# A change to a kernel

A Trainium2 kernel in raw Bass. Each change is traced through the code before it is run; then its result is given, and at the end why.

## The inputs

From the reference program:

~~~python
D_MODEL = 1024
BATCH = 1
SEQ = 256
DEPTH = 2
N_EVEN = (DEPTH + 1) // 2
N_ODD = DEPTH // 2
RMS_EPS = 1e-6
DA_HEADS = 4
DA_HEAD_DIM = 64
DA_V_DIM = 2 * DA_HEAD_DIM
DA_QK_WIDTH = 2 * DA_HEADS * DA_HEAD_DIM
DA_V_WIDTH = DA_HEADS * DA_V_DIM
Q_BLOCK = 128
ROPE_THETA = 500000.0
ROT_DIM = DA_HEAD_DIM // 4
SUBLN_EPS = 1e-5
SC_WIDTH = 512
SC_GROUPS = 8
SC_KERNEL = 3
EVEN_IN_WIDTH = 2 * DA_QK_WIDTH + DA_V_WIDTH + 3 * SC_WIDTH
EVEN_MIX_WIDTH = DA_V_WIDTH + SC_WIDTH
DN_HEADS = 8
DN_HEAD_DIM = 128
DN_WIDTH = DN_HEADS * DN_HEAD_DIM
DN_CONV = 4
DN_CHUNK = 64
ODD_IN_WIDTH = 4 * DN_WIDTH + 2 * DN_HEADS
D_FF = 3584
N_EXPERTS = 8
TOP_K = 2
EXPERT_D_FF = 3584
MOE_BLOCK = 256
PLE_DIM = 256
kernel_name = "hybrid_diffattn_shortconv_gdn_moe_trunk"
~~~

The reference program's inputs, by name, type and shape:

~~~text
x: float32 [1, 256, 1024]
p: float32 [2, 1, 256, 256]
positions: int32 [1, 256]
ln_mix: float32 [2, 1024]
ln_ffn: float32 [2, 1024]
ln_ple: float32 [2, 1024]
ln_final: float32 [1024]
w_in_even: float32 [1, 1024, 3072]
w_out_even: float32 [1, 1024, 1024]
lam_q1: float32 [1, 64]
lam_k1: float32 [1, 64]
lam_q2: float32 [1, 64]
lam_k2: float32 [1, 64]
subln_gain: float32 [1, 128]
conv_w_short: float32 [1, 3, 512]
w_in_odd: float32 [1, 1024, 4112]
conv_w_qkv: float32 [1, 4, 3072]
a_log: float32 [1, 8]
dt_bias: float32 [1, 8]
onorm_gain: float32 [1, 128]
w_out_odd: float32 [1, 1024, 1024]
w1_dense: float32 [1, 1024, 3584]
w3_dense: float32 [1, 1024, 3584]
w2_dense: float32 [1, 3584, 1024]
w_router: float32 [1, 1024, 8]
w1_moe: float32 [1, 8, 1024, 3584]
w3_moe: float32 [1, 8, 1024, 3584]
w2_moe: float32 [1, 8, 3584, 1024]
w_ple_gate: float32 [2, 1024, 1024]
w_ple_proj: float32 [2, 256, 1024]
~~~

## The kernel

This version passes the check below. Parts that the changes do not touch are left out, as marked.

~~~python
import math
from contextlib import ExitStack
import numpy as np
import concourse.bass as bass
from concourse import mybir
F32 = mybir.dt.float32
F32R = mybir.dt.float32r
I32 = mybir.dt.int32
ALU = mybir.AluOpType
ACT = mybir.ActivationFunctionType
AX = mybir.AxisListType.X
P = 128
SEQ = 256
D = 1024
NT = SEQ // P
# ... lines 16 to 19 left out
HEADS_A = 4
# ... lines 21 to 27 left out
HEADS_D = 8
# ... lines 29 to 36 left out
SPLIT = 3
# ... lines 38 to 49 left out
P_QKV_E = 0
P_CONV_E = P_QKV_E + 6
P_OUT_E = P_CONV_E + 6
P_MLP = P_OUT_E + 4
# ... lines 54 to 87 left out
def trunk(nc, a, out):
    ctx = ExitStack()
    with ctx:
        def sb(name, shape, dt=F32):
            return ctx.enter_context(nc.sbuf_tensor(name, shape, dt))
        def sem(name):
            return ctx.enter_context(nc.semaphore(name))
# ... lines 95 to 97 left out
        with ExitStack() as place:
            x_hi, x_lo = (place.enter_context(nc.sbuf_tensor(x, [P, KC * SEQ], F32R)) for x in ("x_hi", "x_lo"))
# ... lines 100 to 129 left out
        oss = sb("oss", [P, NT * HEADS_D])
# ... lines 131 to 150 left out
        ps = ctx.enter_context(nc.psum_tensor("ps", [P, 8, 512], F32))
        def by_chunk(x, n=SEQ):
            return x[:, 0:KC * n].rearrange("p (k s) -> p k s", k=KC)
        xs_hi, xs_lo = by_chunk(x_hi), by_chunk(x_lo)
# ... lines 155 to 167 left out
            def take(self, *dims, dt=F32):
                self.n += 1
                size = int(np.prod(dims))
                v = self.held.enter_context(nc.sbuf_tensor(f"{self.name}{self.n}", [P, size], dt))[:, :]
                if len(dims) == 1:
                    return v
                names = "abcd"[:len(dims)]
                return v.rearrange(f"p ({' '.join(names)}) -> p {' '.join(names)}",
                                   **dict(zip(names[1:], dims[1:])))
# ... lines 177 to 180 left out
        ar = Area("even")
# ... lines 182 to 184 left out
        mix_c = ar.take(4, SEQ)
        cT = ar.take(4, SEQ)
# ... lines 187 to 193 left out
        rows2 = ar.take(P)
        posrow = ar.take(SEQ)
        lamv = ar.take(4, DH)
        lamp = ar.take(2, DH)
        ang = ar.take(NT, HALF_ROT)
        turns = ar.take(NT, HALF_ROT)
        oat = qk[:, 0, :].rearrange("p (t h v) -> p t h v", t=NT, h=HEADS_A)
        osq = qk[:, 1, :].rearrange("p (t h v) -> p t h v", t=NT, h=HEADS_A)
        aTt = cT.rearrange("p (u k) s -> p u k s", u=2)
        ar.close()
        ar = Area("ff")
        sil = ar.take(2, 512)
        gated = ar.take(2, 512)
        g_hi = ar.take(2, 512, dt=F32R)
        g_lo = ar.take(2, 512, dt=F32R)
        sgm = hn
        ptmp = ar.take(2, 512)
# ... lines 211 to 243 left out
        ar = Area("odd")
# ... lines 245 to 248 left out
        def and_in(first, x, at, names, **dims):
            return first, x[:, at:at + HEADS_D * P].rearrange(names, **dims)
        LT = and_in(ar.take(HEADS_D, P), second_hi, 0, "p (h s) -> p h s", h=HEADS_D)
        X = and_in(ar.take(HEADS_D, P), second_hi, 1024, "p (h s) -> p h s", h=HEADS_D)
# ... lines 253 to 268 left out
        raw_in = [sem(f"raw_in{i}") for i in range(RAW)]
        hi_rdy, lo_rdy = sem("hi_rdy"), sem("lo_rdy")
        piece_used = sem("piece_used")
        small_hi, small_lo = sem("small_hi"), sem("small_lo")
        mix_hi, mix_lo = sem("mix_hi"), sem("mix_lo")
        x_in = [sem(f"x_in{t}") for t in range(NT)]
        id_in, rows_in, out_done = sem("id_in"), sem("rows_in"), sem("out_done")
        small_in = sem("small_in")
        p_in, gfin_in = sem("p_in"), sem("gfin_in")
        dve_link, act_link, pool_link = sem("dve_link"), sem("act_link"), sem("pool_link")
        h_ready = sem("h_ready")
        n_std, n_hn, n_ps, n_hi, n_lo = (sem(x) for x in ("n_std", "n_hn", "n_ps", "n_hi", "n_lo"))
        eps_set, st_ps, st_sb = sem("eps_set"), sem("st_ps"), sem("st_sb")
        ang_rdy, cs_rdy, lam_dot, lam_exp = sem("ang_rdy"), sem("cs_rdy"), sem("lam_dot"), sem("lam_exp")
        qkv_sb, v_sb, c_sb, xb_used, rope_done, mix_conv = (sem(x) for x in (
            "qkv_sb", "v_sb", "c_sb", "xb_used", "rope_done", "mix_conv"))
# ... lines 285 to 292 stand in the diff
            "ba_ps", "ba_neg", "ba_exp", "ba_ln", "g_rdy", "cum_ps", "cum_sb", "dcy_rdy"))
        q_pad, cv_done, cv_silu, z_sb, pad_zero = (sem(x) for x in (
            "q_pad", "cv_done", "cv_silu", "z_sb", "pad_zero"))
        l2_sq, l2_ps, l2_sd, l2_fac, l2_bc, l2_done = (sem(x) for x in (
            "l2_sq", "l2_ps", "l2_sd", "l2_fac", "l2_bc", "l2_done"))
        kv_ps, k_sb, vb_sb = sem("kv_ps"), sem("k_sb"), sem("vb_sb")
        rc_ps, dd_rdy, dec_exp, dec_rdy, br_ps, kb_rdy, lt_ps, lt_sb, at_ps, at_sb = (sem(x) for x in (
            "rc_ps", "dd_rdy", "dec_exp", "dec_rdy", "br_ps", "kb_rdy", "lt_ps", "lt_sb", "at_ps", "at_sb"))
        bt_rdy, x1_rdy, x1_ps, x1_sb, p_ps, p_sb, x_ps, x_sb = (sem(x) for x in (
            "bt_rdy", "x1_rdy", "x1_ps", "x1_sb", "p_ps", "p_sb", "x_ps", "x_sb"))
        ksc_rdy, w_ps, w_sb, u_ps, u_sb, od_ps, od_sb, s_ps, s_sb, qg_ps, qg_exp, qg_rdy = (
            sem(x) for x in ("ksc_rdy", "w_ps", "w_sb", "u_ps", "u_sb", "od_ps", "od_sb", "s_ps",
                             "s_sb", "qg_ps", "qg_exp", "qg_rdy"))
        od_sum = sem("od_sum")
        od_ss, od_sd, od_nrm, odT_ps, odT_hi, odT_lo = (sem(x) for x in (
            "od_ss", "od_sd", "od_nrm", "odT_ps", "odT_hi", "odT_lo"))
        lg_ps, lg_max, lg_exp, mk_rdy, rk_ps, tab_rdy = (sem(x) for x in (
            "lg_ps", "lg_max", "lg_exp", "mk_rdy", "rk_ps", "tab_rdy"))
        m_sel, m_xg_ps, m_xhi, m_xlo, m_sT_ps, m_sT = (sem(x) for x in (
            "m_sel", "m_xg_ps", "m_xhi", "m_xlo", "m_sT_ps", "m_sT"))
        m_silu, m_gated, m_gTps, m_ghi, m_glo, m_ysb, m_sc, m_add = (sem(x) for x in (
            "m_silu", "m_gated", "m_gTps", "m_ghi", "m_glo", "m_ysb", "m_sc", "m_add"))
        gffn_in, m_hn, m_hhi, m_hlo, m_y0, m_yhi = (sem(x) for x in ("gffn_in", "m_hn", "m_hhi", "m_hlo", "m_y0", "m_yhi"))
        f_out = sem("f_out")
# ... lines 317 to 322 stand in the diff
            return w.rearrange("(k p) n -> p k n", p=P)[:, :, j * SEQ:(j + 1) * SEQ]
        def part_rows(w, j):
            return w.rearrange("(k p) n -> p k n", p=P)[:, 2 * j:2 * j + 2, :]
        def split_of(n, width):
            return tuple(w[:, n % SPLIT, :].rearrange("p (k n) -> p k n", n=width) for w in (w_hi, w_lo))
        wie, woe, wio, woo = a["w_in_even"][0], a["w_out_even"][0], a["w_in_odd"][0], a["w_out_odd"][0]
        gate_w = [[part_k(a["w_ple_gate"][i], j, half) for j in range(2) for half in range(2)] for i in range(2)]
        proj_w = [[a["w_ple_proj"][i].rearrange("(k p) n -> p k n", p=P)[:, c:c + 1, :] for c in range(2)]
# ... lines 331 to 337 stand in the diff
        static += proj_w[0] + gate_w[0]
        static += [part_n(wio, j) for j in range(12)]
        static += [part_k(wio, j, half) for j in (6, 7) for half in range(2)]
        static += [part_k(woo, j, half) for j in range(2) for half in range(2)]
        assert len(static) == P_MOE
        block = ctx.enter_context(nc.Block())
        @block.sync
        def _(sp):
# ... lines 346 to 375 left out
            for n, src in enumerate(static):
                if n == 3:
                    for dst, at in small:
                        sp.dma_start(dst, at, allow_slow_non_contiguous=True).then_inc(small_in, 16)
# ... lines 380 to 410 left out
        def _(pe):
            def split_wait(n):
                pe.wait_ge(lo_rdy, n + 1)
            def product(acc, lhs, rhs, first, final):
                (lh, ll), (rh, rl) = lhs, rhs
                pe.matmul(acc, lh, rh, start=first, stop=False)
                pe.matmul(acc, lh, rl, start=False, stop=False)
                return pe.matmul(acc, ll, rh, start=False, stop=final)
# ... lines 419 to 425 stand in the diff
                        if t == 0:
# ... lines 427 to 433 stand in the diff
                for c in range(2):
                    for k in range(KC):
                        if c == 0:
                            first(norm, k)
                        last = product(ps[:, bank, c * SEQ:(c + 1) * SEQ],
                                       (wh[:, k, c * P:(c + 1) * P], wl[:, k, c * P:(c + 1) * P]),
                                       (xs_hi[:, k, :], xs_lo[:, k, :]), k == 0, k == KC - 1)
                last.then_inc(piece_used, 1)
            def both_tokens_out(banks, n, norm=None):
                for half in range(2):
                    split_wait(n + half)
                    tokens_out(banks, (xs_hi, xs_lo), n + half, half, norm=norm)
# ... lines 446 to 449 left out
            def norm_x(n):
                for t in range(NT):
                    pe.wait_ge(n_hn, NT * n + t + 1)
                    for k in range(KC):
                        at = (k % 2) * SEQ + t * P
                        last = pe.transpose(ps[:, N_BANK[n] + k // 2, at:at + P], hn[:, t, k * P:(k + 1) * P], ident)
# ... lines 456 to 459 left out
            pe.transpose(ps[:, 4, 0:62], rows1[0:62, :], ident[0:62, 0:62])
            pe.transpose(ps[:, 4, 128:224], rows2[0:96, :], ident[0:96, 0:96]).then_inc(st_ps, 1)
            norm_x(0)
            pe.wait_ge(st_sb, 2)
# ... lines 464 to 472 stand in the diff
                for c in (2 * b, 2 * b + 1):
                    for t in range(NT):
                        at = (c % 2) * SEQ + t * P
                        last = pe.transpose(ps[:, 4 + b, at:at + P], qk[:, t, c * P:(c + 1) * P], ident)
                last.then_inc(qkT_ps, 1)
            def scores(hd):
                for m in range(2):
                    for t in range(NT):
                        last = pe.matmul(ps[:, 2 * (hd % 2) + m, t * SEQ:(t + 1) * SEQ],
                                         qkT[DH * m:DH * (m + 1), hd, t * P:(t + 1) * P],
                                         qkT[DH * m:DH * (m + 1), 4 + hd, :], start=True, stop=True)
# ... lines 484 to 499 stand in the diff
                    pe.wait_ge(aT_sb, hd)
                for kt in range(NT):
                    for t in range(NT):
                        at = kt * SEQ + t * P
                        last = pe.transpose(ps[:, 4, at:at + P], adf[:, hd % 2, t, kt * P:(kt + 1) * P], ident)
                last.then_inc(aT_ps, 1)
# ... lines 506 to 512 stand in the diff
                for t in range(NT):
                    for kt in range(NT):
                        last = pe.matmul(ps[:, 5, t * P:(t + 1) * P],
# ... lines 516 to 521 stand in the diff
                    for t in range(NT):
# ... lines 523 to 531 stand in the diff
                for c in range(2):
                    for t in range(NT):
                        last = pe.transpose(ps[:, 1, c * SEQ + t * P:c * SEQ + (t + 1) * P],
                                            p_tok[:, t, c * P:(c + 1) * P], ident)
                last.then_inc(pT_ps, 1)
            def hidden(m, s, norm=None):
                split_wait(MLP_AT[m, s])
                channels_out(2 * (s % 2) + m, MLP_AT[m, s], norm=norm)
            hidden(0, 0, norm=1)
            hidden(1, 0)
            for s in range(HALF_FJ):
# ... lines 543 to 546 left out
                split_wait(n)
# ... lines 548 to 551 left out
                for c in range(2):
                    for t in range(NT):
                        at = c * SEQ + t * P
                        for half in range(2):
                            cut = slice(half * 512, (half + 1) * 512)
                            last = product(ps[:, 4 + 2 * t + half, :],
                                           (g_hi[:, s % 2, at:at + P], g_lo[:, s % 2, at:at + P]),
                                           (wh[:, c, cut], wl[:, c, cut]),
                                           s == 0 and c == 0, s == HALF_FJ - 1 and c == 1)
                last.then_inc(piece_used, 1)
            def embed(i, wait_piece, wait_h=None):
                pe.wait_ge(pT_lo, i + 1)
                for c in range(2):
# ... lines 565 to 574 left out
                    last.then_inc(piece_used, 1)
                norm_x(2 + 3 * i)
                pe.wait_ge(n_lo, KC * (2 + 3 * i) + 2)
                for j in range(2):
                    for half in range(2):
                        wait_piece(2 + 2 * j + half)
                        tokens_out((4 + 2 * j, 5 + 2 * j), (xs_hi, xs_lo), P_GATE_E * (1 - i) + 2 * i + 2 * j + half,
                                   half, norm=2 + 3 * i if j == 0 else None)
            embed(0, lambda i: split_wait(P_PROJ_E + i))
            norm_x(3)
            pe.wait_ge(small_lo, 2)
            def small_product(norm, bank, width, wh, wl, done):
                for t in range(NT):
                    for k in range(KC):
                        if t == 0:
                            first(norm, k)
                        tok = slice(t * P, (t + 1) * P)
                        last = product(ps[:, bank, t * width:(t + 1) * width], (xs_hi[:, k, tok], xs_lo[:, k, tok]),
# ... lines 593 to 595 left out
            def l2_sum(g):
                pe.wait_ge(l2_sq, g + 1)
                squares = bt[0][:, g % 2].rearrange("p a b -> p (a b)")
                for c in range(2):
                    for t in range(NT):
                        at = t * 8 + (2 * g + c) % 8
                        last = pe.matmul(ps[:, 4 + g // 4, at:at + 1], squares[:, c * SEQ + t * P:c * SEQ + (t + 1) * P],
# ... lines 603 to 615 left out
            for n in range(12):
                split_wait(P_QKV_O + n)
# ... lines 618 to 621 left out
                channels_out(n % 4, P_QKV_O + n)
# ... lines 623 to 636 left out
            both_tokens_out((4, 5), P_Z)
            l2_spread(1)
            pe.wait_ge(cum_sb, 1)
            both_tokens_out((6, 7), P_Z + 2)
# ... lines 641 to 767 left out
            for t in range(NT):
                pe.wait_ge(od_nrm, t + 1)
                for hd in range(HEADS_D):
                    at = (hd % 2) * SEQ + t * P
                    last = pe.transpose(ps[:, hd // 2, at:at + P], AT[:, t, hd, :], ident)
# ... lines 773 to 775 left out
            for j in range(2):
                both_tokens_out((4 + 2 * j, 5 + 2 * j), P_OUT_O + 2 * j)
# ... lines 778 to 809 left out
            with pe.Fori(0, nblk) as b:
                def ready(i):
                    pe.wait_ge(lo_rdy, b * PER_BLOCK + (P_MOE + i + 1))
                def up(m, j):
                    for half in range(2):
                        i = MOE_AT[m, j, half]
                        ready(i)
                        tokens_out((2 * (j % 2) + m,), (xg_hi, xg_lo), i, half, 1)
# ... lines 818 to 828 left out
                for j in range(FJ):
# ... lines 830 to 840 left out
                    for part in range(2):
# ... lines 842 to 844 left out
                        for half in range(2):
                            for c in range(2):
                                at = (2 * part + c) * P
                                cut = slice(half * 512, (half + 1) * 512)
                                last = product(ps[:, 4 + half, :],
                                               (g_hi[:, j % 2, at:at + P], g_lo[:, j % 2, at:at + P]),
# ... lines 851 to 854 left out
                        last.then_inc(piece_used, 1)
# ... lines 856 to 861 left out
        def _(act):
            count = [0]
            def link(ins):
                count[0] += 1
                ins.then_inc(act_link, 1)
                act.wait_ge(act_link, count[0])
            def split(n, used, landed):
                act.wait_ge(raw_in[n % RAW], landed)
                if used is not None:
                    act.wait_ge(piece_used, used)
                act.activation(w_hi[:, n % SPLIT, :], raw[:, n % RAW, :], ACT.Copy).then_inc(hi_rdy, 1)
            ahead = [0]
            def splits(upto):
                while ahead[0] <= upto:
                    n = ahead[0]
                    if n in (P_PROJ_E, P_PROJ_E + 1):
                        act.wait_ge(raw_in[n % RAW], 16 * (n // RAW + 1))
                        act.wait_ge(piece_used, n - SPLIT + 1)
                        act.activation(w_hi[:, n % SPLIT, 0:D], raw[:, n % RAW, 0:D], ACT.Copy).then_inc(hi_rdy, 1)
                    else:
                        split(n, n - SPLIT + 1 if n >= SPLIT else None, 16 * (n // RAW + 1))
                    ahead[0] += 1
            def load_table(f):
                link(act.activation(table, eps6[:, 0:1], f))
            def norm_std(n, h_wait):
                load_table(ACT.Sqrt)
                for t in range(NT):
                    h_wait(t)
                    link(act.activation(hn[:, t, :], h[:, t, :], ACT.Square, accum_out=ssq[:, n, t:t + 1]))
# ... lines 891 to 894 left out
            def norm_hi(n):
                for k in range(KC):
                    act.wait_ge(n_ps, 4 * n + k // 2 + 1)
                    act.activation(xs_hi[:, k, :], ps[:, N_BANK[n] + k // 2, (k % 2) * SEQ:(k % 2 + 1) * SEQ], ACT.Copy,
# ... lines 899 to 909 left out
            for n in range(2):
                splits(P_QKV_E + 2 * n + 3)
                act.wait_ge(piece_used, P_QKV_E + 2 * n + 2)
                for t in range(NT):
                    act.activation(qk[:, t, n * 512:(n + 1) * 512], ps[:, 4 + 2 * n + t, :], ACT.Copy).then_inc(qkv_sb, 1)
            splits(P_QKV_E + 7)
            act.wait_ge(piece_used, P_QKV_E + 6)
            for t in range(NT):
                act.activation(vt[:, t, :], ps[:, t, :], ACT.Copy).then_inc(v_sb, 1)
# ... lines 919 to 958 stand in the diff
                               ACT.Copy, scale=gT[:, G_SUB:G_SUB + 1]).then_inc(mix_hi, 1)
            splits(P_OUT_E + 5)
            act.wait_ge(h_ready, H_AT[1][0])
            act.dma_start(p_tok[:, :, :], a["p"][0, 0].rearrange("(t p) d -> p t d", p=P)).then_inc(p_in, 16)
# ... lines 963 to 965 left out
            for s in range(HALF_FJ):
                splits(MLP_AT[0, s] + 2)
                act.wait_ge(piece_used, MLP_AT[0, s] + 1)
# ... lines 969 to 971 left out
                act.activation(g_hi[:, s % 2, :], gated[:, s % 2, :], ACT.Copy).then_inc(gated_hi, 1)
            def p_first(i):
                act.wait_ge(pT_ps, i + 1)
                act.activation(p_hi, ps[:, 1, :].rearrange("p (c s) -> p c s", c=2), ACT.Copy).then_inc(pT_hi, 1)
# ... lines 976 to 987 left out
            embed(0, lambda i: splits(P_PROJ_E + i), lambda i: act.wait_ge(piece_used, P_PROJ_E + i))
# ... lines 989 to 997 left out
            def square(g):
                if g >= 2:
                    act.wait_ge(l2_ps, g - 1)
                act.activation(bt[0][:, g % 2].rearrange("p a b -> p (a b)"),
                               qkvT[:, 2 * g:2 * g + 2, :].rearrange("p a b -> p (a b)"), ACT.Square).then_inc(l2_sq, 1)
# ... lines 1003 to 1009 left out
            def silu_z(j):
                splits(P_Z + 2 * j + 3)
                act.wait_ge(piece_used, P_Z + 2 * j + 2)
                for t in range(NT):
                    act.activation(zs[:, t, j * 512:(j + 1) * 512], ps[:, 4 + 2 * j + t, :], ACT.Silu).then_inc(z_sb, 1)
            for n in range(6):
# ... lines 1016 to 1019 left out
                for m in range(2):
                    i = P_QKV_O + 2 * n + m
                    splits(i + 2)
                    act.wait_ge(piece_used, i + 1)
# ... lines 1024 to 1026 left out
                    act.activation(upo[:, n % 2, 2 * m:2 * m + 2, DN_TAPS - 1:], pair, ACT.Copy).then_inc(q_pad, 1)
# ... lines 1028 to 1044 left out
            for t in range(NT):
                for b in range(2):
                    act.wait_ge(kv_ps, 4 * t + 2 + b + 1)
                    act.activation(ktok[:, t, 4 * b:4 * b + 4, :], ps[:, 4 * t + b, :].rearrange(
                        "p (c s) -> p c s", c=4), ACT.Copy).then_inc(k_sb, 1)
            def head_squares(t):
                act.wait_ge(od_sb, 2 * t + 2)
                act.activation(odq[:, t, :, :], AT[:, t, :, :], ACT.Square).then_inc(od_ss, 1)
            def head_roots(t):
                act.wait_ge(od_sum, t + 1)
                act.activation(osd[:, 8 * t:8 * t + 8], oss[:, 8 * t:8 * t + 8], ACT.Sqrt, scale=1.0 / P,
# ... lines 1056 to 1062 left out
            for t in range(NT):
                for g in range(2):
                    act.wait_ge(x1_ps, 2 * t + g + 1)
                    act.activation(X[t][:, 4 * g:4 * g + 4, :], out_of(2 * t + g), ACT.Copy).then_inc(x1_sb, 1)
            for l in range(1, LEVELS):
                for t in range(NT):
                    for g in range(2):
                        act.wait_ge(p_ps, at_level(l, t, g))
                        act.activation(pm[t][:, g], out_of(2 * t + g), ACT.Copy).then_inc(p_sb, 1)
            for g in range(2):
                act.wait_ge(u_ps, g + 1)
                act.activation(un[0][:, 4 * g:4 * g + 4, :], out_of(g), ACT.Copy).then_inc(u_sb, 1)
            for g in range(2):
                act.wait_ge(w_ps, g + 1)
                act.activation(nwT[:, 4 * g:4 * g + 4, :], out_of(6 + g), ACT.Copy, scale=-1.0).then_inc(w_sb, 1)
            for g in range(2):
                act.wait_ge(s_ps, g + 1)
                act.activation(S1[:, 4 * g:4 * g + 4, :], out_of(4 + g), ACT.Copy).then_inc(s_sb, 1)
# ... lines 1081 to 1085 left out
            for g in range(2):
                act.wait_ge(u_ps, 2 + g + 1)
                act.activation(un[1][:, 4 * g:4 * g + 4, :], out_of(6 + g), ACT.Copy).then_inc(u_sb, 1)
# ... lines 1089 to 1092 left out
            for b in range(4):
                act.wait_ge(odT_ps, b + 1)
                act.activation(xs_hi[:, 2 * b:2 * b + 2, :], ps[:, b, :].rearrange("p (c s) -> p c s", c=2), ACT.Copy,
# ... lines 1096 to 1103 left out
            for t in range(NT):
                act.wait_ge(m_hn, t + 1)
                act.activation(hn_hi[:, t, :], hn[:, t, :], ACT.Copy).then_inc(m_hhi, 1)
# ... lines 1107 to 1110 left out
            def tokens_hi(done):
                for q in range(2):
                    act.wait_ge(m_xg_ps, done + (q + 1))
                    act.activation(xg_hi[:, 4 * q:4 * q + 4, :], ps[:, 6 + q, :].rearrange("p (c s) -> p c s", c=4),
                                   ACT.Copy).then_inc(m_xhi, 1)
# ... lines 1116 to 1118 left out
            with act.Fori(0, nblk) as b:
                at = [SPLIT]
                def pieces(upto):
                    while at[0] <= upto:
                        i = at[0]
                        split(i, b * PER_BLOCK + (P_MOE + i - SPLIT + 1),
                              b * (16 * PER_BLOCK // RAW) + 16 * ((P_MOE + i) // RAW + 1))
                        at[0] += 1
                def silu_of(j):
                    i = MOE_AT[0, j, 1]
                    pieces(i + 2)
                    act.wait_ge(piece_used, b * PER_BLOCK + (P_MOE + i + 1))
# ... lines 1131 to 1134 left out
                act.activation(gslot, ps[:, 6, SEQ:SEQ + 1], ACT.Copy)
                act.activation(selT, ps[:, 6, 0:SEQ], ACT.Copy).then_inc(m_sT, 1)
                for j in range(FJ):
# ... lines 1138 to 1142 left out
                    act.activation(g_hi[:, j % 2, :], ps[:, 2 * (j % 2), :], ACT.Copy).then_inc(m_ghi, 1)
# ... lines 1144 to 1146 left out
                for half in range(2):
                    if half == 0:
                        act.wait_ge(m_y0, b + 1)
                    else:
                        act.wait_ge(piece_used, b * PER_BLOCK + (P_MOE + PER_BLOCK))
                    act.activation(y_hi[:, half * 512:(half + 1) * 512], ps[:, 4 + half, :], ACT.Copy,
# ... lines 1153 to 1157 left out
            def tail_pieces(upto):
                while tail[0] <= min(upto, 5):
# ... lines 1160 to 1162 left out
                    act.wait_ge(piece_used, nblk * PER_BLOCK + (P_MOE + i - SPLIT + 1))
                    act.activation(w_hi[:, i % SPLIT, 0:width], raw[:, i % RAW, 0:width], ACT.Copy).then_inc(hi_rdy, 1)
                    tail[0] += 1
            embed(1, tail_pieces, lambda i: act.wait_ge(piece_used, nblk * PER_BLOCK + (P_MOE + i)))
# ... lines 1167 to 1183 left out
        def _(dve):
            count = [0]
            def link(ins):
                count[0] += 1
                ins.then_inc(dve_link, 1)
                dve.wait_ge(dve_link, count[0])
            def split(n, hi_count, width=PIECE):
                dve.wait_ge(hi_rdy, hi_count)
                dve.tensor_tensor(w_lo[:, n % SPLIT, 0:width], raw[:, n % RAW, 0:width],
                                  w_hi[:, n % SPLIT, 0:width].bitcast(F32), ALU.subtract).then_inc(lo_rdy, 1)
            ahead = [0]
            def splits(upto):
                while ahead[0] <= upto:
                    n = ahead[0]
                    split(n, n + 1, D if n in (P_PROJ_E, P_PROJ_E + 1) else PIECE)
                    ahead[0] += 1
# ... lines 1200 to 1207 left out
            def norm_lo(n):
                for k in range(KC):
                    dve.wait_ge(n_hi, KC * n + 2 * (k // 2) + 2)
                    dve.scalar_tensor_tensor(xs_lo[:, k, :], ps[:, N_BANK[n] + k // 2, (k % 2) * SEQ:(k % 2 + 1) * SEQ],
                                             gT[:, GAIN_AT[n] + k:GAIN_AT[n] + k + 1], xs_hi[:, k, :].bitcast(F32),
                                             ALU.mult, ALU.subtract).then_inc(n_lo, 1)
# ... lines 1214 to 1229 left out
            link(dve.tensor_scalar(turns, ang, 1.0 / (2 * math.pi), 12582912.0, ALU.mult, ALU.add))
            link(dve.tensor_scalar(turns, turns, 12582912.0, None, ALU.subtract))
            for part in TWO_PI:
                link(dve.scalar_tensor_tensor(ang, turns, -part, ang, ALU.mult, ALU.add))
            link(dve.tensor_scalar(cs[:, 1], ang, math.pi - 1e-6, -(math.pi - 1e-6), ALU.min, ALU.max))
            link(dve.scalar_tensor_tensor(ang, cs[:, 1], -1.0, cs[:, 1], ALU.mult, ALU.max))
            dve.tensor_scalar(cs[:, 0], ang, -1.0, math.pi / 2, ALU.mult, ALU.add).then_inc(ang_rdy, 1)
# ... lines 1237 to 1241 left out
            dve.tensor_reduce(lamd[:, :], lamp[:, :, :], AX, ALU.add).then_inc(lam_dot, 1)
            dve.wait_ge(lam_exp, 1)
            link(dve.scalar_tensor_tensor(nlam[:, :], lame[:, 1:2], LAM0, lame[:, 0:1], ALU.subtract, ALU.subtract))
            splits(P_QKV_E + 5)
            dve.wait_ge(cs_rdy, 1)
            for t in range(NT):
# ... lines 1248 to 1254 left out
                link(dve.tensor_tensor(rt[:, 3], x1, sin, ALU.mult))
                dve.tensor_tensor(x1, rt[:, 0], rt[:, 1], ALU.subtract)
                link(dve.tensor_tensor(x2, rt[:, 2], rt[:, 3], ALU.add))
                dve.engine_nop().then_inc(rope_done, 1)
                splits(P_QKV_E + 6 + t)
# ... lines 1260 to 1274 stand in the diff
                    for m in range(4):
                        tap = gT[:, G_CW + 4 * j + m:G_CW + 4 * j + m + 1]
                        src = upad[:, m, j:j + SEQ]
                        if j == 0:
                            last = dve.tensor_scalar(mix_c[:, m, :], src, tap, None, ALU.mult)
# ... lines 1280 to 1290 stand in the diff
                    dve.tensor_tensor(sm[:, hd % 2, 2 * m:2 * m + 2, :], ps[:, 2 * (hd % 2) + m, :].rearrange(
                        "p (t s) -> p t s", t=NT), maskb, ALU.add).then_inc(sm_read, 1)
# ... lines 1293 to 1305 stand in the diff
                link(dve.tensor_scalar(erc[:, u, 2:4], erc[:, u, 2:4], nlam[:, 0:1], None, ALU.mult))
                if hd >= 2:
                    dve.wait_ge(aT_ps, hd - 1)
                for t in range(NT):
                    last = dve.tensor_scalar(adf[:, u, t, :], sm[:, u, t, :], erc[:, u, t:t + 1], None, ALU.mult)
                link(last)
                for t in range(NT):
                    last = dve.scalar_tensor_tensor(adf[:, u, t, :], sm[:, u, 2 + t, :], erc[:, u, 2 + t:3 + t],
# ... lines 1314 to 1355 stand in the diff
            norm_hn(1)
            splits(P_MLP + 2)
            norm_lo(1)
            for s in range(HALF_FJ):
                splits(MLP_AT[1, s] + 2)
                dve.wait_ge(piece_used, MLP_AT[1, s] + 1)
# ... lines 1362 to 1364 left out
                dve.tensor_tensor(g_lo[:, s % 2, :], gated[:, s % 2, :], g_hi[:, s % 2, :].bitcast(F32),
                                  ALU.subtract).then_inc(gated_lo, 1)
            def p_second(i):
                dve.wait_ge(pT_hi, i + 1)
                dve.tensor_tensor(p_lo, ps[:, 1, :].rearrange("p (c s) -> p c s", c=2), p_hi.bitcast(F32),
                                  ALU.subtract).then_inc(pT_lo, 1)
            p_second(0)
            splits(P_PROJ_E + 1)
            dve.wait_ge(piece_used, P_PROJ_E)
# ... lines 1374 to 1390 left out
            embed(0, lambda i: splits(P_PROJ_E + i), lambda i: dve.wait_ge(piece_used, P_PROJ_E + i))
# ... lines 1392 to 1398 left out
            link(dve.tensor_tensor(ba[:, :, 8:16], ba[:, :, 8:16], over(dtb[:, :], NT), ALU.add))
# ... lines 1400 to 1402 left out
            link(dve.tensor_scalar(yexp[:, :, 0:8], yexp[:, :, 0:8], 1.0, None, ALU.add))
            dve.reciprocal(beta[:, :, :], yexp[:, :, 0:8])
            link(dve.scalar_tensor_tensor(gdec[:, :, :], ba[:, :, 8:16], 0.0, yln[:, :, :], ALU.max, ALU.add))
            dve.scalar_tensor_tensor(gdec[:, :, :], gdec[:, :, :], -1.0, over(ealog[:, :], NT), ALU.mult, ALU.mult).then_inc(g_rdy, 1)
            def conv(n):
# ... lines 1408 to 1410 left out
                for j in range(DN_TAPS):
                    for m in range(4):
# ... lines 1413 to 1417 left out
                        else:
                            last = dve.scalar_tensor_tensor(qkvT[:, ch, :], src, tap, qkvT[:, ch, :], ALU.mult, ALU.add)
# ... lines 1420 to 1430 left out
            for n in range(6):
                if n == 3:
# ... lines 1433 to 1435 left out
                    dve.tensor_tensor(dcy[:, :, 1, :], cum[:, :, 1, :], cum[:, :, 0, :], ALU.subtract).then_inc(cum_sb, 1)
# ... lines 1437 to 1455 left out
            def head_scale(t):
                dve.wait_ge(od_ss, t + 1)
                dve.tensor_reduce(oss[:, 8 * t:8 * t + 8], odq[:, t], AX, ALU.add).then_inc(od_sum, 1)
# ... lines 1459 to 1466 left out
            for t in range(NT):
                for g in range(2):
                    dve.wait_ge(rc_ps, 2 * t + g + 1)
                    for c in range(4):
                        hd = 4 * g + c
                        last = dve.tensor_scalar(AT[:, t, hd, :], ps[:, g, c * P:(c + 1) * P],
                                                 cum[:, t, 0, hd:hd + 1], 0.0, ALU.subtract, ALU.min)
# ... lines 1474 to 1477 left out
            for t in range(NT):
# ... lines 1479 to 1488 left out
                for g in range(2):
                    dve.wait_ge(bt_rdy, u + g + 1)
                    dve.tensor_tensor(XT[:, t, 4 * g:4 * g + 4, :], over(ident, 4), bt[t][:, g], ALU.subtract).then_inc(x1_rdy, 1)
            dve.wait_ge(k_sb, 4)
            for l in range(1, LEVELS):
                for t in range(NT):
# ... lines 1495 to 1498 left out
                    for g in range(2):
# ... lines 1500 to 1505 left out
                        if l < LEVELS - 1:
                            dve.wait_ge(x1_sb, 2 * t + g + 1)
                            dve.tensor_tensor(X[t][:, heads, :], X[t][:, heads, :], out_of(4 + g), ALU.subtract)
                        dve.tensor_tensor(XT[:, t, heads, :], XT[:, t, heads, :], out_of(6 + g),
                                          ALU.subtract).then_inc(x_sb, 1)
# ... lines 1511 to 1524 left out
            for b in range(4):
                dve.wait_ge(odT_hi, b + 1)
                dve.scalar_tensor_tensor(xs_lo[:, 2 * b:2 * b + 2, :], ps[:, b, :].rearrange("p (c s) -> p c s", c=2),
                                         gT[:, G_ON:G_ON + 1], xs_hi[:, 2 * b:2 * b + 2, :].bitcast(F32),
                                         ALU.mult, ALU.subtract).then_inc(odT_lo, 1)
# ... lines 1530 to 1533 left out
            for j in range(2):
                splits(P_OUT_O + 2 * j + 3)
                dve.wait_ge(piece_used, P_OUT_O + 2 * j + 2)
# ... lines 1537 to 1543 left out
            def tokens_lo(done):
                for q in range(2):
                    dve.wait_ge(m_xhi, done + (q + 1))
                    dve.tensor_tensor(xg_lo[:, 4 * q:4 * q + 4, :], ps[:, 6 + q, :].rearrange("p (c s) -> p c s", c=4),
                                      xg_hi[:, 4 * q:4 * q + 4, :].bitcast(F32), ALU.subtract).then_inc(m_xlo, 1)
# ... lines 1549 to 1555 left out
            for t in range(NT):
                dve.wait_ge(m_hhi, t + 1)
                dve.tensor_tensor(hn_lo[:, t, :], hn[:, t, :], hn_hi[:, t, :].bitcast(F32), ALU.subtract).then_inc(m_hlo, 1)
            dve.wait_ge(lg_ps, 1)
            link(dve.tensor_copy(r_l, ps[:, 4, 0:NT * NE].rearrange("p (t e) -> p t e", t=NT)))
            link(dve.tensor_reduce(r_mx, r_l, AX, ALU.max))
# ... lines 1562 to 1568 left out
            link(dve.tensor_tensor(r_gt, r_gt, r_eq, ALU.add))
            link(dve.tensor_reduce(r_rank, r_gt.rearrange("p t (e f) -> p t e f", e=NE), AX, ALU.add))
# ... lines 1571 to 1574 left out
            link(dve.tensor_reduce(r_s, r_e, AX, ALU.add))
# ... lines 1576 to 1583 left out
            link(dve.tensor_scalar(posb[:, :, 0:NE], r_im, -1.0, None, ALU.add))
# ... lines 1585 to 1588 left out
            link(dve.tensor_reduce(r_ord, w3, AX, ALU.add))
# ... lines 1590 to 1616 left out
            with dve.Fori(0, nblk) as b:
                at = [SPLIT]
# ... lines 1619 to 1624 left out
                for j in range(FJ):
                    i = MOE_AT[1, j, 1]
                    pieces(i + 2)
                    dve.wait_ge(piece_used, b * PER_BLOCK + (P_MOE + i + 1))
# ... lines 1629 to 1639 left out
                    dve.tensor_tensor(g_lo[:, j % 2, :], ps[:, 2 * (j % 2), :], g_hi[:, j % 2, :].bitcast(F32),
                                      ALU.subtract).then_inc(m_glo, 1)
                tokens_lo(b * 2 + 2)
                pieces(PER_BLOCK + 1)
                for half in range(2):
                    cut = slice(half * 512, (half + 1) * 512)
                    dve.wait_ge(m_yhi, b * 2 + (half + 1))
                    dve.scalar_tensor_tensor(y_lo[:, cut], ps[:, 4 + half, :], gslot[:, 0:1], y_hi[:, cut].bitcast(F32),
                                             ALU.mult, ALU.subtract).then_inc(m_ysb, 1)
# ... lines 1649 to 1658 left out
            embed(1, tail_pieces, lambda i: dve.wait_ge(piece_used, nblk * PER_BLOCK + (P_MOE + i)))
# ... lines 1660 to 1681 left out
~~~

## The check

Each version is built for the chip and then run in the instruction-level simulator with its race detector on. The run must end, and the outputs must be finite and agree with the reference within bounds. A version can fail by a data race, a semaphore race, a deadlock, NaN or inf, wrong values, a read of memory that it has not written, or a refusal by the build. The simulator fills memory that was never written with NaN and refuses most reads of bytes that still belong to an earlier tile.

## Change 1, to the kernel above

~~~diff
--- before.py
+++ after.py
@@ -285,8 +285,9 @@
         qkT_ps, qkT_sb = sem("qkT_ps"), sem("qkT_sb")
         sc_ps, sm_read, sm_rdy, ex_done, a_done = (sem(x) for x in (
             "sc_ps", "sm_read", "sm_rdy", "ex_done", "a_done"))
-        aT_ps, aT_sb, av_ps, o_sb, o_ss, o_sd, o_nrm, oT_ps = (sem(x) for x in (
-            "aT_ps", "aT_sb", "av_ps", "o_sb", "o_ss", "o_sd", "o_nrm", "oT_ps"))
+        aT_ps, aT_sb, av_ps, o_sb, o_sd, o_nrm, oT_ps = (sem(x) for x in (
+            "aT_ps", "aT_sb", "av_ps", "o_sb", "o_sd", "o_nrm", "oT_ps"))
+        sc_hi, sc_lo = sem("sc_hi"), sem("sc_lo")
         silu_sb, gated_sb, gated_hi, gated_lo = sem("silu_sb"), sem("gated_sb"), sem("gated_hi"), sem("gated_lo")
         pT_ps, pT_hi, pT_lo, sgm_sb = sem("pT_ps"), sem("pT_hi"), sem("pT_lo"), sem("sgm_sb")
         ba_ps, ba_neg, ba_exp, ba_ln, g_rdy, cum_ps, cum_sb, dcy_rdy = (sem(x) for x in (
@@ -317,6 +318,7 @@
         H_AT = {1: (3, 4), 2: (6, 8), 3: (11, 12), 4: (15, 16), 6: (19, 20)}
         H_MOE = (3, 4)
         N_BANK = (0, 4, 4, 4, 0, 4)
+        CONV_BANK = (2, 6, 7, 6, 7, 6)
         def part_k(w, j, half):
             return w.rearrange("(k p) n -> p k n", p=P)[:, 4 * half:4 * half + 4, j * 512:(j + 1) * 512]
         def part_n(w, j):
@@ -331,7 +333,7 @@
                   for i in range(2)]
         static = [part_k(wie, j, half) for j in range(3) for half in range(2)]
         static += [part_n(wie, 2 * j + half) for j in (4, 5, 3) for half in range(2)]
-        static += [part_k(woe, j, half) for j in range(2) for half in range(2)]
+        static += [part_k(woe, j, half) for half in (1, 0) for j in range(2)]
         for m, j in MLP_ORDER:
             w = a[("w1_dense", "w3_dense", "w2_dense")[m]][0]
             static.append(part_n(w, j) if m < 2 else part_rows(w, j))
@@ -419,7 +421,7 @@
             def first(norm, k):
                 if norm is not None:
                     pe.wait_ge(n_lo, KC * norm + k + 1)
-            def tokens_out(banks, x, n, half, tiles=NT, norm=None):
+            def tokens_out(banks, x, n, half, tiles=NT, norm=None, opening=0):
                 wh, wl = split_of(n, 512)
                 for t in range(tiles):
                     for k in range(4):
@@ -427,7 +429,7 @@
                             first(norm, 4 * half + k)
                         xk = tuple(v[:, 4 * half + k, t * P:(t + 1) * P] for v in x)
                         last = product(ps[:, banks[t], :], xk, (wh[:, k, :], wl[:, k, :]),
-                                       half == 0 and k == 0, half == 1 and k == 3)
+                                       half == opening and k == 0, half == 1 - opening and k == 3)
                 last.then_inc(piece_used, 1)
             def channels_out(bank, n, norm=None):
                 wh, wl = split_of(n, SEQ)
@@ -464,9 +466,6 @@
             both_tokens_out((4, 5), P_QKV_E, norm=0)
             both_tokens_out((6, 7), P_QKV_E + 2)
             both_tokens_out((0, 1), P_QKV_E + 4)
-            for m in range(2):
-                split_wait(P_CONV_E + m)
-                channels_out(2 + m, P_CONV_E + m)
             pe.wait_ge(rope_done, NT)
             pe.wait_ge(qkv_sb, 4)
             for b in range(4):
@@ -484,16 +483,25 @@
                 last.then_inc(sc_ps, 1)
             def conv_piece(i):
                 split_wait(P_CONV_E + i)
+                if i == 1:
+                    pe.wait_ge(qkT_sb, 4)
+                if i == 3:
+                    pe.wait_ge(c_sb, 2)
                 if i >= 4:
                     pe.wait_ge(xb_used, i - 3)
-                channels_out(6 + i % 2, P_CONV_E + i)
+                channels_out(CONV_BANK[i], P_CONV_E + i)
+            def mix_out(j, half):
+                n = P_OUT_E + 2 * (1 - half) + j
+                split_wait(n)
+                tokens_out((2 * j, 2 * j + 1), (xs_hi, xs_lo), n, half, opening=1)
+            conv_piece(0)
             pe.wait_ge(qkT_sb, 4)
             pe.wait_ge(v_sb, 2)
             scores(0)
+            conv_piece(1)
+            pe.wait_ge(c_sb, 1)
+            scores(1)
             conv_piece(2)
-            pe.wait_ge(c_sb, 2)
-            scores(1)
-            conv_piece(3)
             for hd in range(HEADS_A):
                 pe.wait_ge(a_done, hd + 1)
                 if hd >= 1:
@@ -506,7 +514,8 @@
                 if hd + 2 < HEADS_A:
                     pe.wait_ge(sm_read, 2 * (hd + 1))
                     scores(hd + 2)
-                    conv_piece(4 + hd)
+                if hd + 3 < 6:
+                    conv_piece(3 + hd)
                 pe.wait_ge(aT_sb, hd + 1)
                 if hd >= 1:
                     pe.wait_ge(o_sb, hd)
@@ -516,6 +525,10 @@
                                          aTt[:, hd % 2, kt, t * P:(t + 1) * P],
                                          vt[:, kt, hd * P:(hd + 1) * P], start=(kt == 0), stop=(kt == NT - 1))
                 last.then_inc(av_ps, 1)
+            pe.wait_ge(sm_read, 2 * HEADS_A)
+            pe.wait_ge(sc_lo, 2)
+            mix_out(0, 1)
+            mix_out(1, 1)
             pe.wait_ge(o_nrm, 1)
             for b in range(2):
                 for hd in (2 * b, 2 * b + 1):
@@ -523,9 +536,9 @@
                         at = (hd % 2) * SEQ + t * P
                         last = pe.transpose(ps[:, 4 + b, at:at + P], oat[:, t, hd, :], ident)
                 last.then_inc(oT_ps, 1)
-            pe.wait_ge(mix_lo, 3)
-            for j in range(2):
-                both_tokens_out((2 * j, 2 * j + 1), P_OUT_E + 2 * j)
+            pe.wait_ge(mix_lo, 2)
+            mix_out(0, 0)
+            mix_out(1, 0)
             norm_x(1)
             def turn_p(i):
                 pe.wait_ge(p_in, 16 * (i + 1))
@@ -919,40 +932,63 @@
             act.wait_ge(small_in, SMALL_IN)
             act.activation(wba_hi[:, :, :], wba[:, :, :], ACT.Copy).then_inc(small_hi, 1)
             act.activation(wrt_hi[:, :, :], wrt[:, :, :], ACT.Copy).then_inc(small_hi, 1)
-            for m in range(2):
-                splits(P_CONV_E + m + 2)
-                act.wait_ge(piece_used, P_CONV_E + m + 1)
-                act.activation(cT[:, 2 * m:2 * m + 2, :], ps[:, 2 + m, :].rearrange("p (c s) -> p c s", c=2),
-                               ACT.Copy).then_inc(c_sb, 1)
             for b in range(2):
                 act.wait_ge(qkT_ps, b + 1)
                 act.activation(qkT[:, 2 * b:2 * b + 2, :], ps[:, 4 + b, :].rearrange("p (c s) -> p c s", c=2),
                                ACT.Copy).then_inc(qkT_sb, 1)
+            splits(P_CONV_E + 2)
+            def c_first(m):
+                act.wait_ge(piece_used, P_CONV_E + m + 1)
+                act.activation(cT[:, 2 * m:2 * m + 2, :], ps[:, CONV_BANK[m], :].rearrange("p (c s) -> p c s", c=2),
+                               ACT.Copy).then_inc(c_sb, 1)
             def exps(hd):
                 act.wait_ge(sm_rdy, hd + 1)
                 for i in range(4):
                     last = act.activation(sm[:, hd % 2, i, :], sm[:, hd % 2, i, :], ACT.Exp, scale=DH ** -0.5,
                                           bias=nb[:, hd % 2, i:i + 1], accum_out=esum[:, hd % 2, i:i + 1])
                 last.then_inc(ex_done, 1)
-            splits(P_CONV_E + 4)
-            exps(0)
-            splits(P_CONV_E + 5)
-            for hd in range(HEADS_A):
-                if hd + 1 < HEADS_A:
-                    exps(hd + 1)
+            def probs_in(hd):
                 act.wait_ge(aT_ps, hd + 1)
                 if hd >= 2:
                     act.wait_ge(av_ps, hd - 1)
                 act.activation(aTt[:, hd % 2, :, :], ps[:, 4, :].rearrange("p (k s) -> p k s", k=NT),
                                ACT.Copy).then_inc(aT_sb, 1)
-                if hd == 1:
-                    splits(P_OUT_E)
+            def heads_in(hd):
+                act.wait_ge(av_ps, hd + 1)
+                act.activation(oat[:, :, hd, :], ps[:, 5, 0:SEQ].rearrange("p (t v) -> p t v", t=NT), ACT.Copy)
+                for t in range(NT):
+                    at = t * HEADS_A + hd
+                    last = act.activation(osq[:, t, hd, :], ps[:, 5, t * P:(t + 1) * P], ACT.Square,
+                                          accum_out=oss[:, at:at + 1])
+                last.then_inc(o_sb, 1)
+            def sc_first(m):
+                act.wait_ge(mix_conv, 2 * m + 2)
+                act.activation(xs_hi[:, 4 + 2 * m:6 + 2 * m, :], mix_c[:, 2 * m:2 * m + 2, :], ACT.Copy).then_inc(sc_hi, 1)
+            c_first(0)
+            splits(P_CONV_E + 3)
+            exps(0)
+            c_first(1)
+            splits(P_CONV_E + 4)
+            exps(1)
+            probs_in(0)
+            splits(P_CONV_E + 5)
+            heads_in(0)
+            exps(2)
+            probs_in(1)
+            splits(P_OUT_E)
+            heads_in(1)
+            exps(3)
+            probs_in(2)
+            splits(P_OUT_E + 1)
+            heads_in(2)
             load_table(ACT.Sqrt)
-            act.wait_ge(o_ss, 1)
+            probs_in(3)
+            sc_first(0)
+            sc_first(1)
+            heads_in(3)
+            act.wait_ge(o_sb, HEADS_A)
             act.activation(osd[:, 0:8], oss[:, 0:8], ACT.Sqrt, scale=1.0 / P, bias=eps5[:, 0:1]).then_inc(o_sd, 1)
-            splits(P_OUT_E + 1)
-            act.wait_ge(mix_conv, 4)
-            act.activation(xs_hi[:, 4:8, :], mix_c, ACT.Copy).then_inc(mix_hi, 1)
+            splits(P_OUT_E + 2)
             for b in range(2):
                 act.wait_ge(oT_ps, b + 1)
                 act.activation(xs_hi[:, 2 * b:2 * b + 2, :], ps[:, 4 + b, :].rearrange("p (c s) -> p c s", c=2),
@@ -1260,15 +1296,15 @@
             dve.wait_ge(small_hi, 2)
             dve.tensor_tensor(wba_lo[:, :, :], wba[:, :, :], wba_hi[:, :, :].bitcast(F32), ALU.subtract).then_inc(small_lo, 1)
             dve.tensor_tensor(wrt_lo[:, :, :], wrt[:, :, :], wrt_hi[:, :, :].bitcast(F32), ALU.subtract).then_inc(small_lo, 1)
-            splits(P_CONV_E + 3)
             for b in range(2, 4):
                 dve.wait_ge(qkT_ps, b + 1)
                 dve.tensor_copy(qkT[:, 2 * b:2 * b + 2, :], ps[:, 4 + b, :].rearrange("p (c s) -> p c s", c=2)).then_inc(qkT_sb, 1)
+            splits(P_CONV_E + 2)
             def gate_in(m):
                 dve.wait_ge(c_sb, m + 1)
                 dve.wait_ge(piece_used, P_CONV_E + 2 + m + 1)
                 dve.tensor_tensor(upad[:, 2 * m:2 * m + 2, SC_TAPS - 1:], cT[:, 2 * m:2 * m + 2, :],
-                                  ps[:, 6 + m, :].rearrange("p (c s) -> p c s", c=2), ALU.mult).then_inc(xb_used, 1)
+                                  ps[:, CONV_BANK[2 + m], :].rearrange("p (c s) -> p c s", c=2), ALU.mult).then_inc(xb_used, 1)
             def taps():
                 dve.wait_ge(xb_used, 2)
                 for j in range(SC_TAPS):
@@ -1280,11 +1316,15 @@
                         else:
                             last = dve.scalar_tensor_tensor(mix_c[:, m, :], src, tap, mix_c[:, m, :], ALU.mult, ALU.add)
                     link(last)
-            def gate_out():
-                dve.wait_ge(piece_used, P_CONV_E + 6)
-                for m in range(4):
-                    dve.tensor_tensor(mix_c[:, m, :], mix_c[:, m, :],
-                                      ps[:, 6 + m // 2, (m % 2) * SEQ:(m % 2 + 1) * SEQ], ALU.mult).then_inc(mix_conv, 1)
+            def gate_out(m):
+                dve.wait_ge(piece_used, P_CONV_E + 4 + m + 1)
+                for c in range(2):
+                    dve.tensor_tensor(mix_c[:, 2 * m + c, :], mix_c[:, 2 * m + c, :],
+                                      ps[:, CONV_BANK[4 + m], c * SEQ:(c + 1) * SEQ], ALU.mult).then_inc(mix_conv, 1)
+            def sc_second(m):
+                dve.wait_ge(sc_hi, m + 1)
+                dve.tensor_tensor(xs_lo[:, 4 + 2 * m:6 + 2 * m, :], mix_c[:, 2 * m:2 * m + 2, :],
+                                  xs_hi[:, 4 + 2 * m:6 + 2 * m, :].bitcast(F32), ALU.subtract).then_inc(sc_lo, 1)
             def masked(hd):
                 dve.wait_ge(sc_ps, hd + 1)
                 for m in range(2):
@@ -1293,13 +1333,7 @@
                 dve.wait_ge(sm_read, 2 * (hd + 1))
                 link(dve.tensor_reduce(mx[:, hd % 2, :], sm[:, hd % 2], AX, ALU.max))
                 dve.tensor_scalar(nb[:, hd % 2, :], mx[:, hd % 2, :], -(DH ** -0.5), None, ALU.mult).then_inc(sm_rdy, 1)
-            masked(0)
-            splits(P_CONV_E + 4)
-            for hd in range(HEADS_A):
-                if hd + 1 < HEADS_A:
-                    masked(hd + 1)
-                if hd < 2:
-                    gate_in(hd)
+            def mixed(hd):
                 u = hd % 2
                 dve.wait_ge(ex_done, hd + 1)
                 link(dve.reciprocal(erc[:, u, :], esum[:, u, :]))
@@ -1314,42 +1348,42 @@
                                                     adf[:, u, t, :], ALU.mult, ALU.add)
                 last.then_inc(a_done, 1)
                 dve.wait_ge(a_done, hd + 1)
-                if hd >= 1:
-                    dve.wait_ge(av_ps, hd)
-                    dve.tensor_copy(oat[:, :, hd - 1, :], ps[:, 5, 0:SEQ].rearrange(
-                        "p (t v) -> p t v", t=NT)).then_inc(o_sb, 1)
-                if hd == 0:
-                    splits(P_CONV_E + 5)
-                if hd == 1:
-                    splits(P_OUT_E)
-                if hd == 3:
-                    taps()
-            dve.wait_ge(av_ps, HEADS_A)
-            dve.tensor_copy(oat[:, :, HEADS_A - 1, :], ps[:, 5, 0:SEQ].rearrange(
-                "p (t v) -> p t v", t=NT)).then_inc(o_sb, 1)
-            dve.wait_ge(o_sb, HEADS_A)
+            masked(0)
+            splits(P_CONV_E + 3)
+            mixed(0)
+            masked(1)
+            splits(P_CONV_E + 4)
+            gate_in(0)
+            mixed(1)
+            masked(2)
+            splits(P_CONV_E + 5)
+            gate_in(1)
+            mixed(2)
+            masked(3)
+            taps()
+            splits(P_OUT_E)
+            mixed(3)
+            gate_out(0)
+            splits(P_OUT_E + 1)
+            gate_out(1)
+            for m in range(2):
+                sc_second(m)
             o3 = oat.rearrange("p t h v -> p (t h) v")
-            q3 = osq.rearrange("p t h v -> p (t h) v")
-            link(dve.tensor_tensor(q3, o3, o3, ALU.mult))
-            dve.tensor_reduce(oss[:, 0:8], q3, AX, ALU.add).then_inc(o_ss, 1)
-            gate_out()
             dve.wait_ge(o_sd, 1)
             link(dve.reciprocal(ors[:, 0:8], osd[:, 0:8]))
             dve.tensor_tensor(o3, o3, along(ors[:, 0:8], P), ALU.mult).then_inc(o_nrm, 1)
-            splits(P_OUT_E + 1)
-            dve.wait_ge(mix_hi, 1)
-            dve.tensor_tensor(xs_lo[:, 4:8, :], mix_c, xs_hi[:, 4:8, :].bitcast(F32), ALU.subtract).then_inc(mix_lo, 1)
+            splits(P_OUT_E + 2)
             def add_h(t, half, src):
                 piece = h[:, t, half * 512:(half + 1) * 512]
                 return dve.tensor_tensor(piece, piece, src, ALU.add)
             for b in range(2):
-                dve.wait_ge(mix_hi, b + 2)
+                dve.wait_ge(mix_hi, b + 1)
                 dve.scalar_tensor_tensor(xs_lo[:, 2 * b:2 * b + 2, :], ps[:, 4 + b, :].rearrange("p (c s) -> p c s", c=2),
                                          gT[:, G_SUB:G_SUB + 1], xs_hi[:, 2 * b:2 * b + 2, :].bitcast(F32),
                                          ALU.mult, ALU.subtract).then_inc(mix_lo, 1)
+            splits(P_OUT_E + 3)
             for j in range(2):
-                splits(P_OUT_E + 2 * j + 3)
-                dve.wait_ge(piece_used, P_OUT_E + 2 * j + 2)
+                dve.wait_ge(piece_used, P_OUT_E + j + 3)
                 for t in range(NT):
                     add_h(t, j, ps[:, 2 * j + t, :]).then_inc(h_ready, 1)
             dve.wait_ge(h_ready, H_AT[1][1])
~~~

### Trace

1. Hunks in order.
- Semaphores: `o_ss` goes; `sc_hi` and `sc_lo` arrive.
- `CONV_BANK = (2, 6, 7, 6, 7, 6)` is added.
- `static` lists the `woe` pieces with half 1 first (pieces 12 to 15).
- `tokens_out` gains `opening`.
- PE: conv pieces 0 and 1 move behind the q/k transposes, `conv_piece` gains waits, `mix_out` is split by half, and `mix_lo` is awaited at 2.
- ACT: `c_first`, `probs_in`, `heads_in` and `sc_first` appear in an unrolled order; ACT now writes `oat`, `osq`, `oss`.
- DVE: `gate_in` reads `CONV_BANK[2 + m]`, `gate_out` is split, `sc_second` is added, and the loop is unrolled into `masked`, `mixed`, `gate_in`, `taps`.
- DVE tail: the `mix_hi` counts drop by one and the `piece_used` waits change.

2. Does the piece numbering agree? With `n = P_OUT_E + 2 * (1 - half) + j`, half 1 takes 12 and 13, and half 0 takes 14 and 15, as `static` lists them. `start` comes at half 1, k 0 and `stop` at half 0, k 3. Banks 0 and 1 (j=0) and 2 and 3 (j=1) each hold one open group, and the transposes between go to banks 4 and 5. The numbering holds.

3. PSUM banks.
- Conv 0 writes bank 2, whose norm readers finished before the n_lo waits. `scores(1)` reuses bank 2 after `c_sb` 1.
- Conv 1 writes bank 6 after `qkT_sb` 4, and conv 2 writes bank 7 after the same wait.
- Conv 3 writes bank 6 after `c_sb` 2, which follows the read by `c_first(1)`.
- Conv 4 (bank 7) waits `xb_used` 1 and conv 5 (bank 6) waits `xb_used` 2; `gate_in(0)` reads bank 7 and `gate_in(1)` bank 6.
- `mix_out(0,1)` and `mix_out(1,1)` follow `sm_read` 8, so banks 0 to 3 are free.
- Bank 5 is read only by `heads_in`; the next product waits `o_sb` hd. The oT transposes follow `o_nrm`, hence `o_sd`, hence `o_sb` 4.
No bank is left exposed.

4. Can the three queues block one another? Conv pieces 6 to 8 split with `piece_used` 4 to 6. ACT piece 9 needs `piece_used` 7 (conv 0), which comes before `scores(0)`. `exps(0)` needs `masked(0)`, and `mixed(0)` needs `exps(0)`. `exps(1)` needs `masked(1)`, which follows `mixed(0)` and `sc_ps` 2. Piece 11 needs `piece_used` 9 (conv 2), and DVE's split 11 then feeds conv 5 in hd 2. In a middle trip, hd 1, PE needs `a_done` 2, `aT_sb` 1, `sm_read` 4, `xb_used` 1, `lo_rdy` 11, `aT_sb` 2 and `o_sb` 1; each is produced without needing PE's later work. At the end, ACT piece 17 needs `piece_used` 15, i.e. `mix_out(0,0)`, which needs `lo_rdy` 15 and `mix_lo` 2, both available. DVE's waits of 15 and 16 match pieces 14 and 15. No cycle shows; the raw-buffer loads on the sync queue are left out.

5. `sc_first(0)` overwrites `xs_hi[:, 4:6]` after `mix_conv` 2, and `gate_out(0)` waits only `piece_used` 11. Could conv 5 still be reading `xs_hi`? ACT runs `probs_in(3)` first, with `aT_ps` 4. That increment sits on hd 3's transposes, behind conv 5 on PE, and the Trainium skill's tensor-engine page says matmuls start and complete in program order. Conv 5 is finished by then.

6. `oat` and `osq` are `qk[:, 0]` and `qk[:, 1]`. PE's transposes of `qk` all precede `av_ps` 1, so `heads_in(0)` may write there. The index `at = t * HEADS_A + hd` agrees with `o3`'s `(t h)` order, and `oss` is 16 wide. The self-wait `act.wait_ge(o_sb, HEADS_A)` stands before the Sqrt. These writes are covered.

7. The area lines hold another alias: `aTt = cT.rearrange("p (u k) s -> p u k s", u=2)`. So `aTt[:, 0]` is `cT[:, 0:2]` and `aTt[:, 1]` is `cT[:, 2:4]`. Writers are `c_first(m)` and `probs_in(hd)`, both on ACT. Readers are PE's value products and DVE's `gate_in(m)`, which reads `cT[:, 2 * m:2 * m + 2, :]`. Is `gate_in(0)` finished before `probs_in(0)` writes the same bytes?

8. In the old order DVE ran `gate_in(hd)` inside trip hd before the `a_done` increment of that trip. PE's transposes waited `a_done` hd+1, and ACT's copy waited `aT_ps` hd+1. That chain placed the read before the overwrite.

9. The new DVE order is `masked(0)`, split 9, `mixed(0)` (which raises `a_done` to 1), `masked(1)`, split 10, `gate_in(0)`. The new ACT order is `exps(1)`, `probs_in(0)`, split 11. What ACT has awaited by `probs_in(0)`:
- `sm_rdy` 2, raised by `masked(1)`, which precedes `gate_in(0)`;
- `aT_ps` 1, behind PE's wait on `a_done` 1, which also precedes `gate_in(0)`;
- `piece_used` 8 for `c_first(1)` and piece 10.
`gate_in(0)`'s own increment is `xb_used` 1. Its first taker on another engine is PE's `conv_piece(4)` in hd 1, after the transposes that raise `aT_ps` to 2. Nothing places the DVE read of `cT[:, 0:2]` before ACT's write of `aTt[:, 0]`.

10. Does the same hold for m = 1? `mixed(1)` raises `a_done` to 2, then come `masked(2)`, split 11 and `gate_in(1)`. `probs_in(1)` needs `aT_ps` 2 and follows `exps(2)`, which took `sm_rdy` 3 from `masked(2)`. `xb_used` 2 is first awaited at `conv_piece(5)` in hd 2. So the read of `cT[:, 2:4]` and the write of `aTt[:, 1]` are unordered as well. The value could be right by timing, since four Exp activations lie between `masked` and the copy, but no wait ensures it; DVE and ACT are independent queues.

11. Remaining places. `masked(2)` overwrites `sm[:, 0]` after `mixed(0)` has read it on the same queue and waited `a_done` 1. `adf` reuse waits `aT_ps` hd-1. `sc_second` waits `sc_hi`. All operands are SBUF, or PSUM read by ACT or DVE, and no instruction has two PSUM inputs, so each is legal.

12. Weighing. The banks, counts and numbering hold, and no deadlock is found. The fault is the overlay of `aTt` on `cT`: moving `gate_in` behind `mixed` drops the ordering that `a_done` gave, twice. The race detector should meet it at `gate_in(0)` against `probs_in(0)`, before any output is compared. The forecast is a data race in SBUF.

Verdict before the run: it fails with a data race (chance of passing: 5 in 100).

### Result

The version failed with a data race.

~~~text
RaceCondition: Single-core race (core 0)
WRITE(even5) without proper synchronization with prior op READ(even5) which is DVE instruction #79, but this WRITE is only synchronized with DVE instructions through #77.
Prior Instruction I-7239 : DVE TensorTensor wait:S[piece_used]>=9 out=[dt.float32@even6_set+2:[[1032, 128], [258, 2], [1, 256]]] in=[dt.float32@even5_set:[[1024, 128], [1, 512]], dt.float32@ps_set+3584:[[4096, 128], [1, 512]]] op=AluOpType.mult  update:S[xb_used]++1
Current Instruction I-5999 : ACT Activation wait:S[aT_ps]>=1 out=[dt.float32@even5_set:[[1024, 128], [1, 512]]] in=[dt.float32@ps_set+2048:[[4096, 128], [1, 512]], 0, 1, 0] func=ActivationFunctionType.Copy  update:S[aT_sb]++1
~~~

## Trying a fix

Step 9 found it: `even5` is `cT`. I-7239 is `gate_in(0)`, reading columns 0-511 with bank 7 after `piece_used` 9; I-5999 is `probs_in(0)`, overwriting them after `aT_ps` 1. The copy must await `xb_used` 1; step 10's twin, `probs_in(1)`, needs `xb_used` 2.

~~~diff
--- before.py
+++ after.py
@@ -950,4 +950,6 @@
             def probs_in(hd):
                 act.wait_ge(aT_ps, hd + 1)
+                if hd < 2:
+                    act.wait_ge(xb_used, hd + 1)
                 if hd >= 2:
                     act.wait_ge(av_ps, hd - 1)
~~~

Each copy now follows the gate product that read its half of `cT`. The new risk is a deadlock. `gate_in(0)` needs `masked(1)`, split 10 and conv 2, all fed before `probs_in(0)`. `gate_in(1)` needs `exps(1)`, split 11 and conv 3, which PE issues before awaiting `aT_sb` 1; none needs `probs_in(1)`. A fault hidden behind the first remains possible in the left-out raw-buffer waits, but the printed chains close. Chance of passing: 88 in 100.

The patched version passed the check.

The pass confirms that the patch ends the race without a deadlock in the simulator; the patched version was not run on a chip. It cures the fault: each overwrite of a half of `cT` now follows its gate product. It gives up the freedom of `probs_in(0)` and `probs_in(1)` to overlap those products. The second wait was not tested alone, though step 10's pair needs it.

## Why change 1 failed

The rule is the message's: a write must be ordered after an earlier read of the same bytes. Before the change, `gate_in(hd)` ran ahead of the `a_done` increment that led to ACT's copy.

A run on a chip could go wrong: the Trainium skill's overview says engines run in parallel and synchronise only through semaphores. If ACT ran first, the gate would multiply probabilities instead of `cT`; how often is not known.

The trace in hindsight. The forecast was right, and step 9 decided it. Steps 7, 8 and 10 hold as well.

False: step 3, "Bank 5 is read only by `heads_in`". ACT also reads it for `qkT` (`ps[:, 4 + b, :]`, b=1), and ACT and DVE read it after the oT transposes; `qkT_sb` 4 covers the first of these.

Step 10's second pair, `gate_in(1)` against `probs_in(1)`, was not reached by the failing run; the patched version orders it too. Step 4 noted that the raw loads are left out; the patched version's run settles that doubt about a deadlock for the simulator.

To carry over. When reads or writes are reordered across engine queues, list every view that aliases a buffer and, for each overwrite, check that the writer's waits reach past the last read on the other engine, not merely some earlier increment of that engine.
